# A change to a kernel

A Trainium2 kernel in raw Bass. Each change is traced through the code before it is run; then its result is given, and at the end why.

## The inputs

From the reference program:

~~~python
D_MODEL = 1024
BATCH = 1
SEQ = 256
DEPTH = 1
N_FOX_HEADS = 8
FOX_HEAD_DIM = 64
FOX_WIDTH = N_FOX_HEADS * FOX_HEAD_DIM
N_DIFF_HEADS = 4
DIFF_QK_DIM = 64
DIFF_V_DIM = 2 * DIFF_QK_DIM
DIFF_QK_WIDTH = N_DIFF_HEADS * 2 * DIFF_QK_DIM
DIFF_WIDTH = N_DIFF_HEADS * DIFF_V_DIM
MIX_WIDTH = FOX_WIDTH + DIFF_WIDTH
IN_SIZES = (FOX_WIDTH, FOX_WIDTH, FOX_WIDTH, N_FOX_HEADS,
            DIFF_QK_WIDTH, DIFF_QK_WIDTH, DIFF_WIDTH)
IN_WIDTH = sum(IN_SIZES)
IN_SPLITS = tuple(int(v) for v in np.cumsum(IN_SIZES)[:-1])
ROPE_THETA = 500000.0
ROPE_DIM = DIFF_QK_DIM // 4
D_FF = 2816
FFN_RESIDUAL_WEIGHT = 0.5
Q_BLOCK = 128
RMS_EPS = 1e-6
DEPTH_2 = 2
HEAD_DIM = 64
ROT_DIM = HEAD_DIM // 4
NORM_EPS = 1e-6
SB_HEADS = 4
NSA_HEADS = 8
NSA_GROUPS = 2
NSA_HPG = NSA_HEADS // NSA_GROUPS
NSA_CMP_LEN = 32
NSA_CMP_STRIDE = 16
NSA_CMP_HIDDEN = 2 * HEAD_DIM
NSA_SEL_LEN = 64
NSA_SEL_N = 16
NSA_WINDOW = 512
NSA_FORCED_SCORE = 1.0e4
DSA_HEADS = 4
DSA_IDX_HEADS = 8
def setup_inputs(seed=0):
    out = dict(first_inputs(seed))
    for name, value in second_inputs(seed + 1).items():
        if name != "x":
            out[name + "_2"] = value
    return out
def setup_inputs(seed=0):
    import zlib
    import numpy as np
    out = dict(_drawn_inputs(seed))
    spreads = {}
    factors = {'ffn1_post_g': 3.334,
     'mix_post_g': 3.116,
     'fox_forget_b': 8.0,
     'diff_lambda_q1': 8.0,
     'diff_subln_g': 3.782,
     'ffn2_pre_g': 4.312,
     'ffn2_post_g': 5.721,
     'ffn1_norm_2': 5.329,
     'mix_norm_2': 3.568,
     'nsa_q_norm_2': 8.0,
     'nsa_k_norm_2': 8.0,
     'nsa_cmp_pe_2': 3.966,
     'dsa_q_norm_2': 8.0,
     'dsa_k_norm_2': 8.0,
     'ffn2_norm_2': 6.838}
    for name, (base, spread) in spreads.items():
        noise = np.random.default_rng([zlib.crc32(name.encode()), seed]).standard_normal(out[name].shape)
        drawn = base * np.exp(spread * noise) if base else spread * noise
        out[name] = jnp.asarray(drawn.astype(out[name].dtype))
    for name, factor in factors.items():
        out[name] = (out[name] * factor).astype(out[name].dtype)
    return out
~~~

## The kernel

This version passes the check below. Parts that the changes do not touch are left out, as marked.

~~~python
from contextlib import ExitStack
from functools import partial
import numpy as np
import concourse.bass as bass
from concourse import mybir
F32 = mybir.dt.float32
F32R = mybir.dt.float32r
BF16 = mybir.dt.bfloat16
ALU = mybir.AluOpType
ACT = mybir.ActivationFunctionType
AX = mybir.AxisListType
P = 128
S = 256
NT = S // P
D = 1024
KC = D // P
# ... lines 17 to 19 left out
UNIT = 2048
RAW_SLOTS = 3
W_SLOTS = 4
# ... lines 23 to 31 left out
        self.eng, self.sem, self.n = eng, sem, 0
# ... lines 33 to 37 left out
def const_arrays():
    j = np.arange(P)[:, None]
    t = np.arange(P)[None, :]
    cols = {}
    cols["ident"] = np.eye(P)
    cols["cumsum"] = (j <= t) * 1.0
    cols["ones"] = np.ones((P, P))
    cols["ones_neg"] = -np.ones((P, P))
    cols["tail_neg"] = (j >= t) * -1.0
    cols["past"] = (j < t) * 1.0
    cols["causal"] = np.concatenate([(t > j) * NEG, np.zeros((P, P)), (t > j) * NEG], axis=1)
# ... lines 49 to 52 left out
    pos = np.arange(S)
    for name, dim in (("16", 16), ("8", 8)):
        c, s = rope(pos, dim)
        for nm, v in (("cos", c), ("sin", s)):
            cols[nm + name] = v.reshape(NT, P, dim // 2).transpose(1, 0, 2).reshape(P, -1)
    nc_blocks = S // 16 - 1
    c, s = rope(np.arange(nc_blocks) * 16 + 31, 16)
    for nm, v in (("coscmp", c), ("sincmp", s)):
        full = np.zeros((P, 8))
        full[:2 * nc_blocks] = np.tile(v, (2, 1))
        cols[nm] = full
    end = np.arange(nc_blocks) * 16 + 31
    vis = (end[None, None, :] <= (np.arange(NT)[None, :, None] * P + np.arange(P)[:, None, None]))
    cols["cmpvis"] = (vis * 1.0).reshape(P, -1)
    cols["cmpbias"] = ((~vis) * NEG).reshape(P, -1)
# ... lines 68 to 70 left out
    cols["headdiag"] = bd
    place, at = {}, 0
    for name, v in cols.items():
# ... lines 74 to 76 left out
    table = np.concatenate([v for v in cols.values()] + [(j >= t) * NEG, fold], axis=1).astype(np.float32)
    return table, place
def build(nc, A, place, out):
    with ExitStack() as ctx:
        sems = {}
        def sem(name):
            if name not in sems:
                sems[name] = ctx.enter_context(nc.semaphore(name))
            return sems[name]
# ... lines 86 to 88 left out
        w_hi = [sb(f"w_hi{i}", [P, UNIT], F32R) for i in range(W_SLOTS)]
        w_lo = [sb(f"w_lo{i}", [P, UNIT], F32R) for i in range(W_SLOTS)]
        aT = sb("aT", [P, 2, KC, S], F32R)
        aT_hi, aT_lo = aT[:, 0], aT[:, 1]
        act_hi = [sb(f"act_hi{i}", [P, 2, S], F32R) for i in range(2)]
        act_lo = [sb(f"act_lo{i}", [P, 2, S], F32R) for i in range(2)]
        x = sb("x", [P, NT, D])
        tmp = sb("tmp", [P, 2176])
        qk_t = sb("qk_t", [P, 16, S])
# ... lines 98 to 101 left out
        gate_or_gain = sb("gate_or_gain", [P, NT, 3 * D])
        proj = sb("proj", [P, NT, 3080])
        oT_hi, oT_lo = (sb(f"oT_{i}", [P, 4, S], F32R) for i in ("hi", "lo"))
# ... lines 105 to 107 left out
        forget_hi, forget_lo = (sb(f"forget_{i}", [P, KC * 8], F32R) for i in ("hi", "lo"))
        ps = ctx.enter_context(nc.psum_tensor("ps", [P, 8, 512], F32))
        xn = qk_t[:, 0:8, :].rearrange("p a b -> p (a b)").rearrange("p (t d) -> p t d", t=NT)
        post_gain = gate_or_gain[:, 1, 0:D]
        sg = tmp[:, 0:2 * STEP_F].rearrange("p (t f) -> p t f", t=NT)
        gate_t, up_t = (tmp[:, c:c + 2 * S].rearrange("p (f s) -> p f s", f=2) for c in (2 * S, 4 * S))
        rstd_rows = p_buf[:, :, :, :].rearrange("p a b c -> p (a b c)")[:, D:D + S]
# ... lines 115 to 130 left out
        GU_COLS = (0, STEP_F, P, STEP_F + P)
# ... lines 132 to 141 left out
        hi_ready, lo_ready, unit_used = sem("hi_ready"), sem("lo_ready"), sem("unit_used")
# ... lines 143 to 147 left out
        ss_ready, rstd_ready, x_ready = sem("ss_ready"), sem("rstd_ready"), sem("x_ready")
        tp_done, tmp_ready = sem("tp_done"), sem("tmp_ready")
        half_ready, post_scaled = sem("half_ready"), sem("post_scaled")
# ... lines 151 to 154 left out
        first_loaded, const_loaded, gain_loaded, stored = (sem("first_loaded"), sem("const_loaded"),
                                                           sem("gain_loaded"), sem("stored"))
# ... lines 157 to 161 left out
        n_x = -2 * NT
        info = []
        for ph in phases:
            ph = dict(ph)
            ph["u0"], ph["t0"], ph["x0"], ph["s0"], ph["post0"] = n_units, n_t, n_x, steps, n_post
            ph["B0"], ph["item0"], ph["block0"], ph["mix2_before"] = n_b, n_item, n_block, n_mix2
            kind = ph["kind"]
            n_b += {"ffn": 0, "mix1": 4, "mix2": 10}[kind]
            n_item += {"ffn": 0, "mix1": 8, "mix2": 9}[kind]
            n_block += {"ffn": 0, "mix1": 6, "mix2": 12}[kind]
            n_mix2 += kind == "mix2"
            ph["index"] = len(info)
            n_units += {"ffn": 3 * STEPS, "mix1": UNITS1, "mix2": UNITS2}[kind]
            n_t += 1
            n_x += 2 * NT
# ... lines 177 to 179 left out
            steps += STEPS if kind == "ffn" else 0
            ph["u_end"] = n_units
            info.append(ph)
        n_ss = 0
        for prev, ph in zip([None] + info, info + [None]):
# ... lines 185 to 192 left out
        def load(sp, n, src, slot=None):
            k = n % RAW_SLOTS if slot is None else slot
            if slot is not None or n >= RAW_SLOTS:
                sp.wait_ge(lo_ready, n - (RAW_SLOTS - 1))
            width = 1
            for w in src.shape[1:]:
                width *= w
            dst = raw[k][:, 0:width]
            if len(src.shape) == 3:
                dst = dst.rearrange("p (a b) -> p a b", a=src.shape[1])
            sp.dma_start(dst, src).then_inc(raw_loaded[k], 16)
        def split_hi(act, n, like=None, loads=None):
            k, w = (n if like is None else like) % RAW_SLOTS, (n if like is None else like) % W_SLOTS
            if like is None and n >= n_units:
                return
            act.wait_ge(raw_loaded[k], raw_count(n) if loads is None else 16 * loads)
            if like is not None or n >= W_SLOTS:
                act.wait_ge(unit_used, n - (W_SLOTS - 1))
            nc.scalar.activation(w_hi[w][:, :], raw[k][:, :], ACT.Copy).then_inc(hi_ready, 1)
        def split_lo(dve, n, like=None):
            k, w = (n if like is None else like) % RAW_SLOTS, (n if like is None else like) % W_SLOTS
            if like is None and n >= n_units:
                return
            dve.wait_ge(hi_ready, n + 1)
            nc.vector.tensor_tensor(w_lo[w][:, :], raw[k][:, :], w_hi[w][:, :].bitcast(F32), ALU.subtract)\
                .then_inc(lo_ready, 1)
        def first_half(h):
            return slice(h * UNIT // 2, (h + 1) * UNIT // 2)
        def first_piece(p):
            return slice(p * UNIT // 4, (p + 1) * UNIT // 4)
# ... lines 223 to 227 left out
        def split_piece_hi(act, p):
            act.wait_ge(edge_loaded if p < 2 else raw_loaded[0], 16)
            nc.scalar.activation(w_hi[0][:, first_piece(p)], raw[0][:, first_piece(p)], ACT.Copy)\
                .then_inc(hi_ready if p == 3 else sem("first_hi"), 1)
        def split_piece_lo(dve, p):
            wait_first_piece(dve, p, 0)
            cols = first_piece(p)
            nc.vector.tensor_tensor(w_lo[0][:, cols], raw[0][:, cols], w_hi[0][:, cols].bitcast(F32), ALU.subtract)\
                .then_inc(lo_ready if p == 3 else sem("first_lo"), 1)
        def split_second_hi(act, h):
            act.wait_ge(raw_loaded[1] if h else edge_loaded1, 16)
            nc.scalar.activation(w_hi[1][:, first_half(h)], raw[1][:, first_half(h)], ACT.Copy)\
                .then_inc(hi_ready if h else edge_hi, 1)
        def split_second_lo(dve, h):
            dve.wait_ge(hi_ready if h else edge_hi, 2 if h else 1)
            cols = first_half(h)
            nc.vector.tensor_tensor(w_lo[1][:, cols], raw[1][:, cols], w_hi[1][:, cols].bitcast(F32), ALU.subtract)\
                .then_inc(lo_ready if h else edge_lo, 1)
        sq_out = [buf[:, :, :, :].rearrange("p a b c -> p (a b c)")[:, 0:D] for buf in (p_buf, pt_buf)]
# ... lines 247 to 251 left out
        def rstd_scaled(ph, t):
            return column(32 + ph["pre_c"][t])
# ... lines 254 to 257 left out
        def wait_x(eng, ph, t, h):
# ... lines 259 to 263 left out
            else:
                eng.wait_ge(x_ready, ph["x0"] + 2 * t + h + 1)
# ... lines 266 to 269 left out
        def pool_power(pool, chain, c, second):
            if second is None:
# ... lines 272 to 280 left out
        def pool_pre(pool, chain, ph, t):
# ... lines 282 to 285 left out
            if ph["kind"] == "ffn" and ph["post"]:
                chain(nc.gpsimd.tensor_scalar(rstd_root(ph, t), rstd(ph, t), ROOT_D, None, ALU.mult))
            factor = ph["weight"] if ph["kind"] == "ffn" else SCALE
            nc.gpsimd.tensor_scalar(rstd_scaled(ph, t), rstd(ph, t), factor, None, ALU.mult).then_inc(rstd_ready, 1)
# ... lines 290 to 298 left out
        def pe_transpose_quarter(pe, q, src):
            for c in range(4):
                k = 4 * (q % 2) + c
                last = nc.tensor.transpose(tp(q)[:, c, :], src[:, q // 2, k * P:(k + 1) * P], ident)
# ... lines 303 to 318 left out
                                    ALU.subtract).then_inc(aT_ready, 1)
        def dve_aT_lo(dve, inst, t):
            for q in (2 * t, 2 * t + 1):
                dve_quarter_lo(dve, inst, q)
        def act_quarter_hi(act, inst, q):
            act.wait_ge(tmp_ready, 4 * inst + q + 1)
            nc.scalar.activation(a_quarter(aT_hi, q), tmp_quarter(q), ACT.Copy).then_inc(aT_hi_ready, 1)
        def act_transposed(act, inst, t):
            for q in (2 * t, 2 * t + 1):
                act_quarter_hi(act, inst, q)
        def wait_output(eng, ph, t, h):
            if (t, h) == (NT - 1, 1):
                eng.wait_ge(unit_used, ph["u_end"])
            else:
                eng.wait_ge(half_ready, 3 * ph["index"] + 2 * t + h + 1)
        def half(h):
            return slice(h * 512, (h + 1) * 512)
        def acc_half(t, h):
            return ps[:, 2 * t + h, :]
        def act_post(act, ph, t, h):
            c = ph["post_c"][t]
            scale = rstd_root(ph, t) if ph["kind"] == "ffn" else ROOT_D
# ... lines 341 to 350 stand in the diff
            dve.wait_ge(sem("post_squared"), 4 * ph["post0"] + 2 * t + h + 1)
            dst, gain = xn[:, t, half(h)], post_gain[:, half(h)]
            if ph["kind"] == "ffn":
                ins = nc.vector.scalar_tensor_tensor(dst, acc_half(t, h), rstd_scaled(ph, t), gain, ALU.mult, ALU.mult)
            else:
                ins = nc.vector.tensor_tensor(dst, acc_half(t, h), gain, ALU.mult)
            ins.then_inc(post_scaled, 1)
        def dve_post_residual(dve, ph, t):
            dve.wait_ge(rstd_ready, ph["post_c"][t] + 1)
            for h in range(2):
                dve.wait_ge(post_scaled, 4 * ph["post0"] + 2 * t + h + 1)
                nc.vector.scalar_tensor_tensor(x[:, t, half(h)], xn[:, t, half(h)], column(ph["post_c"][t]),
                                               x[:, t, half(h)], ALU.mult, ALU.add).then_inc(x_ready, 1)
        def act_begin(act, ph):
            act_transposed(act, ph["t0"], 0)
            for p in range(4):
                split_piece_hi(act, p)
            act_quarter_hi(act, ph["t0"], 2)
            split_second_hi(act, 0)
            act_prenorm(act, ph, 0)
            act_quarter_hi(act, ph["t0"], 3)
# ... lines 372 to 391 left out
        def act_boundary(act, prev, ph):
# ... lines 393 to 396 left out
            if ph is None:
# ... lines 398 to 403 left out
            split_hi(act, prev["u_end"] + 2)
            act_prenorm(act, ph, 0)
            act_transposed(act, ph["t0"], 1)
            split_hi(act, prev["u_end"] + 3)
            act_prenorm(act, ph, 1)
        def dve_boundary(dve, prev, ph):
# ... lines 410 to 416 left out
            if ph:
                if prev["kind"] == "mix2":
                    split_lo(dve, prev["u_end"])
                    split_lo(dve, prev["u_end"] + 1)
# ... lines 421 to 428 left out
            if ph:
                if not prev["post"]:
                    split_lo(dve, prev["u_end"] + 2)
                dve_transposed(dve, ph["t0"], 1, ph["gain"])
                dve_aT_lo(dve, ph["t0"], 1)
                if prev["post"]:
                    split_lo(dve, prev["u_end"] + 2)
                split_lo(dve, prev["u_end"] + 3)
# ... lines 437 to 441 left out
        def pe_warm(pe, n):
            for _ in range(n):
                nc.tensor.matmul(ps[:, 7, 0:S], cbf[:, 0:P], cbf[:, 0:S], start=True, stop=True)
        def pe_begin(pe, ph):
# ... lines 446 to 450 left out
            def adder(kh):
                hi, lo = (w[kh][:, :].rearrange("p (k f) -> p k f", k=KC // 2) for w in (w_hi, w_lo))
                def add(t, a, low, ks):
                    w = lo if low else hi
                    for k in ks:
                        c = kh * (KC // 2) + k
                        mm = nc.tensor.matmul(ps[:, 4 + t, :], a[:, c, t * P:(t + 1) * P], w[:, k, :],
                                              start=c == 0 and not low and a is aT_hi, stop=c == KC - 1 and low)
                    return mm
# ... lines 460 to 486 left out
            add(1, aT_hi, True, (3,)).then_inc(unit_used, 1)
# ... lines 488 to 505 left out
            add(1, aT_hi, True, (2, 3)).then_inc(unit_used, 1)
        def sp_ffn(sp, ph):
            w, u0 = A["ffn_units"][ph["ffn"]], ph["u0"]
            for i in range(2 if u0 == 0 else 0, 5 if u0 == 0 else 2):
                load(sp, u0 + i, w[i])
            with sp.Fori(2 if u0 == 0 else 1, STEPS) as s:
                for d in (-1, 0, 1):
                    load(sp, 3 * s + (u0 + d), w[bass.ds(3 * s + d, 1)].rearrange("a p f -> p (a f)"),
                         slot=(u0 + d) % RAW_SLOTS)
            load(sp, u0 + 3 * STEPS - 1, w[3 * STEPS - 1])
        def pe_gate_up_part(pe, ph, t, kh, between=None, bank=4):
            n, late = ph["u0"] + kh, kh == 0
            q = 4 * ph["t0"] + 2 * t + kh + 1
            hi, lo = (w.rearrange("p (k f) -> p k f", k=KC // 2) for w in (w_hi[n % W_SLOTS][:, :], w_lo[n % W_SLOTS][:, :]))
            dst, toks = ps[:, bank + t, :], slice(t * P, (t + 1) * P)
            pe.wait_ge(aT_hi_ready if late else aT_ready, q)
            pe.wait_ge(lo_ready, n + 1)
            for k in range(KC // 2):
# ... lines 524 to 526 left out
                nc.tensor.matmul(dst, aT_hi[:, a, toks], hi[:, k, :], start=a == 0, stop=False)
                nc.tensor.matmul(dst, aT_hi[:, a, toks], lo[:, k, :], start=False, stop=False)
                if not late:
                    last = nc.tensor.matmul(dst, aT_lo[:, a, toks], hi[:, k, :], start=False, stop=a == KC - 1)
            if late:
                pe.wait_ge(aT_ready, q)
                for k in range(KC // 2):
                    last = nc.tensor.matmul(dst, aT_lo[:, k, toks], hi[:, k, :], start=False, stop=False)
            return last
        def pe_gate_up(pe, ph, s, like, between=None, in_turn=False):
# ... lines 537 to 539 left out
            for kh in range(2):
                d = kh - 1
                pe.wait_ge(lo_ready, 3 * s + (u0 + d + 1))
                slot = (3 * like + u0 + d) % W_SLOTS
                hi, lo = (w.rearrange("p (k f) -> p k f", k=KC // 2) for w in (w_hi[slot][:, :], w_lo[slot][:, :]))
                def wide(j):
                    for k in range(KC // 2):
                        a = kh * (KC // 2) + k
                        mm = nc.tensor.matmul(gu_bank(like, j), hi[:, k, GU_COLS[j]:GU_COLS[j] + P], aT[:, :, a, :],
                                              start=a == 0, stop=a == KC - 1, skip_group_check=True)
                    return mm
                def narrow(j):
                    for k in range(KC // 2):
                        a = kh * (KC // 2) + k
                        mm = nc.tensor.matmul(gu_bank(like, j)[:, 0, :], lo[:, k, GU_COLS[j]:GU_COLS[j] + P],
                                              aT_hi[:, a, :], start=False, stop=a == KC - 1, skip_group_check=True)
                    return mm
                if kh == 0:
                    for j in range(4):
                        wide(j)
                    for j in range(4):
                        mm = narrow(j)
                elif in_turn:
# ... lines 563 to 569 left out
                    mm = narrow(3)
                else:
# ... lines 572 to 575 left out
                    mm = wide(3)
                mm.then_inc(unit_used, 1)
                if kh == 0 and between:
                    between()
        def wait_block(eng, ph, s, j):
            if j < 3:
                eng.wait_ge(gu_done, 3 * s + (3 * ph["n0"] + j + 1))
            else:
                eng.wait_ge(unit_used, 3 * s + (ph["u0"] + 1))
# ... lines 585 to 595 left out
        def pe_rows(pe, n, slot, hi_a, lo_a, banks, first, last, tiles=(0, 1), between=None, halves=None,
                    parts=(0, 1), low=None):
            pe.wait_ge(lo_ready, n + 1)
            hi, lo = (w.rearrange("p (c n) -> p c n", c=2) for w in (w_hi[slot][:, :], w_lo[slot][:, :]))
            for t in tiles:
                toks = slice(t * P, (t + 1) * P)
                for h in parts:
                    if h == 1 and between is not None:
                        between()
                    dst = ps[:, banks + 2 * t + h, :]
                    cols = slice(h * 512, (h + 1) * 512)
                    def low_part(c):
                        return nc.tensor.matmul(dst, lo_a[:, c, toks], hi[:, c, cols], start=False,
                                                stop=last and c == 1)
                    for c in range(2):
                        nc.tensor.matmul(dst, hi_a[:, c, toks], hi[:, c, cols], start=first and c == 0, stop=False)
                        nc.tensor.matmul(dst, hi_a[:, c, toks], lo[:, c, cols], start=False, stop=False)
                        if low is None or h == 1:
                            mm = low_part(c)
                    if low is not None and h == 0:
                        low()
                        for c in range(2):
                            mm = low_part(c)
                    if halves is not None and (t, h) != (NT - 1, 1):
                        mm.then_inc(halves, 1)
            return mm
        def pe_down(pe, ph, s, like, first=False):
            n, par = 3 * s + (ph["u0"] + 1), (like - 1) % 2
            pe.wait_ge(act_lo_ready, 2 * s + 2 * ph["s0"])
            if first:
                pe.wait_ge(rstd_rows_ready, ph["ffn_before"] + 1)
            for t in range(NT):
                if first and t == 1:
# ... lines 629 to 634 stand in the diff
            count, after = len(parts), next_of(ph)
            n = ph["u_end"] - count
            def transpose_next():
                if after:
                    pe_transpose_x(pe, after, 0)
            for t in range(NT):
                for i, (hi_a, lo_a) in enumerate(parts):
                    if t == 0 and before:
                        before[i]()
                    final = i == count - 1
                    if t == 1 and final and ffn_end:
                        pe.wait_ge(act_lo_ready, ffn_end)
                    if t == 1 and i == 0 and inside:
                        pe.wait_ge(sem("merged_lo_ready"), 4 * ph["mix2_before"] + 4)
                    low = None
                    if t == 0 and i % 2 == 0 and inside:
                        q = 4 * ph["mix2_before"] + i // 2 + 1
                        pe.wait_ge(sem("merged_hi_ready"), q)
                        low = partial(pe.wait_ge, sem("merged_lo_ready"), q)
# ... lines 654 to 659 stand in the diff
                    mm = pe_rows(pe, n + i, (n + i) % W_SLOTS, hi_a, lo_a, 0, first and i == 0, final, (t,), between,
                                 half_ready if final else None, low=low)
                    if t == 1:
                        mm.then_inc(unit_used, 1)
        def pe_ffn(pe, ph):
            u0, s0, last = ph["u0"], ph["s0"], STEPS - 1
            def part(kh, t, between=None):
                mm = pe_gate_up_part(pe, ph, t, kh, between)
                if t == 1:
                    mm.then_inc(unit_used, 1)
                elif kh == 1:
                    mm.then_inc(gu_t0_done, 1)
            if ph["index"] == 0:
                pe_begin(pe, ph)
            else:
                pe_enter(pe, ph, part)
            def first_acts():
                for t in range(NT):
                    pe_act_transposes(pe, ph, t)
                pe_rstd_rows(pe, ph)
            pe_gate_up(pe, ph, 1, 1, between=first_acts)
            pe_down(pe, ph, 1, 1, first=True)
# ... lines 682 to 692 left out
        def act_step(act, ph, s, like, in_loop=False, last=False):
# ... lines 694 to 701 left out
            if not in_loop and s == 0:
                wait_rstd(act, ph, 0)
                act.wait_ge(gu_t0_done, ph["ffn_before"] + 1)
                for t in range(NT):
                    if t:
                        act.wait_ge(unit_used, u0 + 2)
# ... lines 708 to 713 left out
            def hi(f):
# ... lines 715 to 717 left out
            if like == 1:
# ... lines 719 to 723 left out
                nc.scalar.activation(rstd_rows, ps[:, RSTD_BANK, 0:S], ACT.Copy).then_inc(rstd_rows_ready, 1)
# ... lines 725 to 727 left out
            hi(0)
            silu(1)
            hi(1)
            if last:
                split_hi(act, ph["u_end"] + 1)
        def dve_step(dve, ph, s, like, in_loop=False, last=False):
# ... lines 734 to 758 left out
            def lo(f):
# ... lines 760 to 763 left out
            if like == 1:
                for t in range(NT):
                    dve.wait_ge(act_hi_ready, 2 * s0 + t + 1)
                    toks = slice(t * P, (t + 1) * P)
                    nc.vector.tensor_tensor(act_lo[0][:, :, toks], act_t_psum(t), act_hi[0][:, :, toks].bitcast(F32),
# ... lines 769 to 777 left out
            lo(0)
            up(1)
            lo(1)
            if like == 1:
                split(3)
            if last:
                split(3)
                split_lo(dve, ph["u_end"] + 1)
        def run_steps(eng, ph, step, after_second=None):
# ... lines 787 to 802 left out
        def sp_cols(sp, n, w_ap, c0, w, h):
            k = slice(h * KC // 2, (h + 1) * KC // 2) if w == 512 else slice(0, KC)
            load(sp, n, w_ap.rearrange("(k p) f -> p k f", p=P)[:, k, c0:c0 + w])
        def sp_block(sp, u0, block, w_ap):
            n, c0, w = block
            for h in range(w // 256):
                sp_cols(sp, u0 + n + h, w_ap, c0, w, h)
        def sp_rows(sp, n, w_ap, i):
            load(sp, n, w_ap.rearrange("(c p) n -> p c n", p=P)[:, 2 * i:2 * i + 2, :])
        def pe_quarter(pe, ph, blocks, b, t, h, between=None):
            first, _, w = blocks[b]
            n = ph["u0"] + first + (h if w == 512 else 0)
# ... lines 815 to 817 left out
            hi, lo = (a[n % W_SLOTS][:, :].rearrange("p (k f) -> p k f", f=w) for a in (w_hi, w_lo))
            dst, toks = ps[:, t, 0:w], slice(t * P, (t + 1) * P)
            for a in range(h * KC // 2, (h + 1) * KC // 2):
                k = a % (KC // 2) if w == 512 else a
                nc.tensor.matmul(dst, aT_hi[:, a, toks], hi[:, k, :], start=a == 0, stop=False)
                nc.tensor.matmul(dst, aT_hi[:, a, toks], lo[:, k, :], start=False, stop=False)
                last = nc.tensor.matmul(dst, aT_lo[:, a, toks], hi[:, k, :], start=False, stop=a == KC - 1)
                if between is not None:
                    between(a)
            if t == 1 and (w == 512 or h == 1):
                last.then_inc(unit_used, 1)
            if t == 0 and h == 1:
                last.then_inc(proj_t0, 1)
        def pe_tile(pe, ph, blocks, b, t, between=None):
            for h in range(2):
                pe_quarter(pe, ph, blocks, b, t, h, between)
        def pe_enter_mixer(pe, ph):
            def part(kh, t, between=None):
                mm = pe_gate_up_part(pe, ph, t, kh, between, bank=0)
                if t == 1:
                    mm.then_inc(unit_used, 1)
                elif kh == 1:
                    mm.then_inc(proj_t0, 1)
# ... lines 841 to 843 left out
        def act_evac(act, ph, blocks, b, t, pieces):
            first, _, w = blocks[b]
            if t == 0:
                act.wait_ge(proj_t0, ph["block0"] + b + 1)
            else:
                act.wait_ge(unit_used, ph["u0"] + first + w // 256)
            for dst, c0, scaled in pieces:
                last = nc.scalar.activation(dst, ps[:, t, c0:c0 + dst.shape[1]], ACT.Copy,
                                            scale=(rstd_scaled if scaled else rstd)(ph, t))
            last.then_inc(proj_evac, 1)
        def pe_items(pe, st, items, bank=0):
            first = st["item"]
            for i, (srcs, dst, _) in enumerate(items):
                m = first + i - 3
# ... lines 858 to 860 left out
                for j, src in enumerate(srcs):
                    for t in range(NT):
                        c = (j * NT + t) * P
                        last = nc.tensor.transpose(ps[:, bank + i % 4, c:c + P], src[t], ident)
# ... lines 865 to 869 left out
        def evac_items(eng, st, items, parity, bank=0):
            for i, (srcs, dst, scale) in enumerate(items):
                m = st["item"] + i
                if m % 2 != parity:
                    continue
                eng.wait_ge(items_done, m + 1)
                n = len(srcs)
                src = ps[:, bank + i % 4, 0:n * S].rearrange("p (h s) -> p h s", h=n)
                if parity == 0:
                    nc.scalar.activation(dst, src, ACT.Copy, scale=scale).then_inc(item_act, 1)
                else:
                    nc.vector.tensor_scalar(dst, src, scale, None, ALU.mult).then_inc(item_dve, 1)
# ... lines 882 to 886 left out
        key_cols = (slice(0, P), slice(P, 3 * P))
        def half_rows(ap, hh):
            return ap[hh * HD:(hh + 1) * HD]
        def pe_scores(pe, q, k, bank=SCORE_BANK):
# ... lines 891 to 896 left out
        def dve_masked_max(dve, i, mask, ready, bank=SCORE_BANK):
# ... lines 898 to 903 left out
        def act_exp(act, i, sums, ready, first, done):
            for hh in range(2):
                for t in range(NT):
                    j = 2 * t + hh
                    act.wait_ge(ready, first + 2 * hh + t + 1)
# ... lines 909 to 913 left out
        def att_scores_of(pe, att, b):
            B = att["B0"] + b
# ... lines 916 to 919 left out
        def att_max_of(dve, att, b):
            B = att["B0"] + b
# ... lines 922 to 925 left out
        def att_exp_of(act, att, b):
            B = att["B0"] + b
# ... lines 928 to 930 left out
        def pe_pt(pe, att, b):
            B = att["B0"] + b
# ... lines 933 to 938 left out
        def evac_pt(eng, att, b, hh):
            B = att["B0"] + b
# ... lines 941 to 943 left out
            src, dst = ps[:, att_bank(B) + hh, 0:3 * P], pt_buf[:, B % 2, hh, :]
            if hh == 0:
                nc.scalar.activation(dst, src, ACT.Copy).then_inc(att_pt_act, 1)
            else:
                nc.vector.tensor_copy(dst, src).then_inc(att_pt_dve, 1)
        def o_psum(c):
            return ps[:, O_BANK + c % 2, 0:S]
        def pe_pv(pe, att, b):
# ... lines 952 to 956 left out
            for kt in (1, 0):
                for hh in range(2):
                    last = nc.tensor.matmul(half_rows(o_psum(c), hh)[:, kt * P:S], att["v"](b, hh, kt),
                                            pt_buf[:, B % 2, hh, kt * S:kt * S + S - kt * P],
                                            start=opens and kt == 1, stop=True, skip_group_check=True)
            last.then_inc(att_pv, 1)
        def dve_norm(dve, chain, att, b):
            B = att["B0"] + b
# ... lines 965 to 969 left out
            weight = att["weight"](chain, b)
            for hh in range(2):
                for t in range(NT):
                    p = p_buf[:, B % 2, hh, key_cols[t]]
                    nc.vector.tensor_scalar(p, p, weight[:, 2 * t + hh:2 * t + hh + 1], None, ALU.mult)\
# ... lines 975 to 978 left out
        def dve_o_lo(dve, att, c):
            dve.wait_ge(o_hi_ready, att["C0"] + c + 1)
            hi, lo = att["o"](c)
            nc.vector.tensor_tensor(lo, o_psum(c), hi.bitcast(F32), ALU.subtract).then_inc(o_lo_ready, 1)
# ... lines 983 to 1066 left out
        forget_sb = tmp[0:FH, 0:S]
        FORGET_BANK = 2
        diff_nat = gate_or_gain[:, 1, D:2 * D].rearrange("p (t d) -> p t d", t=NT)
# ... lines 1070 to 1075 left out
        fox = {"B0": 0, "C0": 0, "n": FH // 2, "pair": lambda b: (b, True), "weight": lambda chain, b: row_inv,
# ... lines 1077 to 1181 left out
        def pe_forget(pe):
            pe.wait_ge(sem("forget_split"), 1)
            hi, lo = (w[:, :].rearrange("p (k f) -> p k f", k=KC) for w in (forget_hi, forget_lo))
            dst = ps[0:FH, FORGET_BANK, 0:S]
            for k in range(KC):
                nc.tensor.matmul(dst, hi[:, k, :], aT_hi[:, k, :], start=k == 0, stop=False)
                nc.tensor.matmul(dst, lo[:, k, :], aT_hi[:, k, :], start=False, stop=False)
                last = nc.tensor.matmul(dst, hi[:, k, :], aT_lo[:, k, :], start=False, stop=k == KC - 1)
            last.then_inc(sem("forget_done"), 1)
        def pe_forget_transposes(pe):
            pe.wait_ge(sem("forget_copied"), 1)
            for t in range(NT):
                c = S + t * FH
# ... lines 1195 to 1197 left out
        def act_forget_copy(act):
            act.wait_ge(sem("forget_done"), 1)
            nc.scalar.activation(forget_sb, ps[0:FH, FORGET_BANK, 0:S], ACT.Copy).then_inc(sem("forget_copied"), 1)
        def act_forget_evac(act, ph):
            act.wait_ge(sem("forget_t_done"), 1)
            for t in range(NT):
                c = S + t * FH
# ... lines 1205 to 1230 left out
        def pe_mix1(pe, ph):
# ... lines 1232 to 1246 left out
            for h in range(FH):
                for t in range(NT):
                    for w, part in enumerate((logf_hi, logf_lo)):
                        last = nc.tensor.matmul(c_psum[:, h, t * P:S], part[:, t, h:h + 1].broadcast_to([P, P]),
                                                sums_table[:, 0:S - t * P], start=(t, w) == (0, 0), stop=True,
                                                skip_group_check=True)
# ... lines 1253 to 1274 left out
            for i in range(DH + 2):
# ... lines 1276 to 1281 left out
                elif i < 5:
# ... lines 1283 to 1285 left out
                    mm = rows(i // 2 - 1, i % 2, first=i < 4)
                    if i == 3:
                        mm.then_inc(unit_used, 1)
# ... lines 1289 to 1296 left out
            rows(1, 1, between=inside).then_inc(unit_used, 1)
# ... lines 1298 to 1302 left out
            rows(3, 0, last=True, halves=half_ready, low=lambda: pe.wait_ge(sem("sub_lo_ready"), 2))
            rows(2, 1, parts=(1,)).then_inc(unit_used, 1)
            rows(3, 1, last=True, between=lambda: pe_transpose_x(pe, next_of(ph), 0), halves=half_ready)\
                .then_inc(unit_used, 1)
# ... lines 1307 to 1440 left out
        DIN = 2752
# ... lines 1442 to 1489 left out
        SIDE_BANK, CMP_BANK = 2, 3
        def ev(name, ph):
            return sem(name), ph["mix2_before"] + 1
        def wait(eng, name, ph, times=1):
# ... lines 1494 to 1499 left out
        def attentions(ph):
# ... lines 1501 to 1503 left out
            def weight(chain, b):
# ... lines 1505 to 1523 left out
            def o(c):
                hi, lo = o_chunks(1 + c // 2)
# ... lines 1526 to 1569 left out
        def wait_branch(eng, ph, br, t, h):
            if (t, h) == (NT - 1, 1):
                eng.wait_ge(unit_used, ph["u0"] + (24, 26, 27)[br])
# ... lines 1573 to 1631 left out
        def pool_mix2_loads(pool, ph):
# ... lines 1633 to 1640 left out
            for i, src in enumerate((A["nsa_q_norm_2"][l], A["nsa_k_norm_2"][l, 1], A["nsa_k_norm_2"][l, 2],
                                     A["dsa_q_norm_2"][l], A["dsa_k_norm_2"][l])):
                pool.dma_start(head_gain[:, i, :], src.partition_broadcast(P)).then_inc(loaded, 16)
# ... lines 1644 to 1647 left out
        def pool_mix2(pool, chain, ph):
# ... lines 1649 to 1658 left out
            for t in range(NT):
                for h in range(2):
                    pool.wait_ge(sem("gated1"), 4 * ph["mix2_before"] + 2 * t + h + 1)
                    nc.gpsimd.tensor_tensor(xn[:, t, half(h)], gate_or_gain[:, t, half(h)],
                                            gate_or_gain[:, t, D + h * 512:D + (h + 1) * 512], ALU.add)\
                        .then_inc(sem("merged_ab"), 1)
        def pe_mix2(pe, ph):
# ... lines 1666 to 1671 left out
            def ix_logits(j):
                for t in range(NT):
                    for i in range(4):
                        rows_ = slice(i * IXD, (i + 1) * IXD)
# ... lines 1676 to 1678 left out
            def hidden():
                for i in range(4 * KC):
                    a, j = i // 16, i % 16
                    rows_ = slice(32 * (j % 4), 32 * (j % 4) + 32)
                    mm = nc.tensor.matmul(ps[rows_, CMP_BANK, a * P:(a + 1) * P], cmp_in[:, a, j, :],
                                          cmp_w1[:, a, j, :], start=j < 4, stop=j >= 12, tile_position=(0, 32 * (j % 4)))
                mm.then_inc(ev("hidden_parts", ph)[0], 1)
            def fold():
                wait(pe, "hidden_copied", ph)
                for a in range(2):
                    mm = nc.tensor.matmul(ps[:, CMP_BANK, 2 * P + 32 * a:2 * P + 32 * (a + 1)],
                                          cmp_parts[:, a * P:(a + 1) * P], cmp_fold, start=True, stop=True)
                mm.then_inc(ev("hidden_ready", ph)[0], 1)
# ... lines 1692 to 1742 left out
            for c in range(2):
                for kt in range(NT):
                    for hh in range(2):
                        h = 2 * c + hh
                        last = nc.tensor.matmul(half_rows(o_sb[:, c, :], hh)[:, kt * P:S],
                                                proj[:, kt, 512 + h * HD:512 + (h + 1) * HD],
                                                sb_view(pb, c)[:, hh, kt * S:kt * S + S - kt * P],
                                                start=kt == 0, stop=True, skip_group_check=True)
# ... lines 1751 to 1770 left out
            def branch(n, bank, first, last, t, rows_of=None, between=None):
                mm = pe_rows(pe, u0 + n, (u0 + n) % W_SLOTS, *o_chunks(n - 23), bank, first, last, (t,), between,
                             halves=rows_of and sem(rows_of))
                if t == 1:
                    mm.then_inc(unit_used, 1)
# ... lines 1776 to 1781 left out
            def cmp_values(c):
                wait(pe, "cmp_pt_ready", ph)
                nc.tensor.matmul(o_psum(c), v_diag.rearrange("p h d -> p (h d)")[:, c * P:(c + 1) * P], cmp_p_t,
                                 start=False, stop=True, skip_group_check=True).then_inc(sem("nsa_closed"), 1)
# ... lines 1786 to 1813 left out
            pe_last_rows(pe, ph, [a_chunks(i) for i in range(4)], first=True,
                         inside=lambda: pe_merged_transposes(pe, ph, 1))
        def act_mix2(act, chain, ph):
# ... lines 1817 to 1819 left out
            def evac(b, t):
                if b >= 6:
# ... lines 1822 to 1824 left out
                    pieces = [(gate_or_gain[:, t, c0:c0 + 512], 0, False)]
                elif b == 2:
                    pieces = [(proj[:, t, 0:256], 0, True), (proj[:, t, 256:512], 256, False)]
                elif b == 5:
                    pieces = [(proj[:, t, 2048:DIN - 512], 2048 - (DIN - 768), False)]
                else:
                    c0 = blocks2[b][1]
                    pieces = [(proj[:, t, c0:c0 + 512], 0, False)]
                act_evac(act, ph, all_blocks2, b, t, pieces)
# ... lines 1834 to 1896 left out
            for hh in range(2):
                c = slice(hh * NB, (hh + 1) * NB)
# ... lines 1899 to 1908 left out
            def beside(m, place):
# ... lines 1910 to 1920 left out
                elif m == 1:
                    wait(act, "cmp_pt", ph)
                    nc.scalar.activation(cmp_p_t, ps[0:NH * NB, CMP_BANK, 0:S], ACT.Copy)\
# ... lines 1924 to 1929 left out
            def sigmoid(br):
                g_ = gate_or_gain[:, :, br * D:(br + 1) * D]
# ... lines 1932 to 1947 left out
        def dve_mix2(dve, chain, ph):
# ... lines 1949 to 1965 left out
            def top_k(r0_, r1_):
                for r in range(r0_, r1_):
                    src = ix_score if r == 0 else ix_val
                    for t in range(NT):
                        chain(nc.vector.max(top8[t], src[:, tiles[t]]))
                    chain.wait()
                    for t in range(NT):
                        chain(nc.vector.match_replace(ix_val[:, tiles[t]], top8[t], src[:, tiles[t]], TAKEN))
# ... lines 1974 to 1989 left out
            def qk_normed(i, part, ready):
                loads, groups, first, count = part
# ... lines 1992 to 2003 left out
                rope(dve, chain, qk_nat[:, :, first:first + count, :], count, 8, const("cos16"), const("sin16"),
# ... lines 2005 to 2090 left out
            for i, (half_, tab) in enumerate(((0, cs), (1, sn), (1, cs), (0, sn))):
# ... lines 2092 to 2186 left out
            dve_merged_lo(dve, ph, 0)
            for h in range(2):
                dve_merge(dve, ph, 1, h)
            ahead(27)
            ahead(28)
            dve_merged_lo(dve, ph, 1)
        block = ctx.enter_context(nc.Block())
        @block.sync
        def _(sp):
            first_unit = A["ffn_units"][0][0]
            sp.dma_start(x[:, 0, half(0)], A["x"][0, 0:P, half(0)]).then_inc(sem("x_half_loaded"), 16)
            sp.dma_start(x[:, 0, half(1)], A["x"][0, 0:P, half(1)]).then_inc(x_loaded[0], 16)
            sp.dma_start(raw[0][:, 0:UNIT // 2], first_unit[:, 0:UNIT // 2]).then_inc(edge_loaded, 16)
            sp.dma_start(raw[0][:, UNIT // 2:UNIT], first_unit[:, UNIT // 2:UNIT]).then_inc(raw_loaded[0], 16)
            sp.dma_start(x[:, 1, :], A["x"][0, P:2 * P, :]).then_inc(x_loaded[1], 16)
            second_unit = A["ffn_units"][0][1]
            sp.dma_start(raw[1][:, 0:UNIT // 2], second_unit[:, 0:UNIT // 2]).then_inc(edge_loaded1, 16)
            sp.dma_start(raw[1][:, UNIT // 2:UNIT], second_unit[:, UNIT // 2:UNIT]).then_inc(raw_loaded[1], 16)
            for ph in info:
                if ph["kind"] == "ffn":
                    sp_ffn(sp, ph)
                elif ph["kind"] == "mix1":
# ... lines 2209 to 2219 stand in the diff
            chain(nc.gpsimd.memset(minus_half, -0.5))
            chain.wait()
            n_const = consts.shape[1]
            pool.wait_ge(hi_ready, 2)
            pool.dma_start(consts[:, P:n_const], A["const_table"][:, P:n_const]).then_inc(const_loaded, 16)
            pool.dma_start(notpast, A["const_table"][:, n_const:n_const + P]).then_inc(const_loaded, 16)
            for prev, ph in zip([None] + info, info + [None]):
                pool_boundary(pool, chain, prev, ph)
                if ph is None:
                    break
                if ph["post"]:
                    if ph["post0"] > 0:
                        wait_x(pool, ph, 1, 1)
                    pool.dma_start(post_gain, A[ph["post"]][0].partition_broadcast(P))\
                        .then_inc(gain_loaded, 16)
                after = next_of(ph)
                if after and after["kind"] == "mix1":
                    pool_mix1_loads(pool)
                if after and after["kind"] == "mix2":
                    pool_mix2_loads(pool, after)
                if ph["kind"] == "mix1":
                    pool_mix1(pool, chain, ph)
                if ph["kind"] == "mix2":
                    pool_mix2(pool, chain, ph)
        @block.tensor
        def _(pe):
            for ph in info:
                if ph["kind"] != "ffn":
                    pe.wait_ge(const_loaded, 16 * 2)
                    pe.wait_ge(sem("masks_ready"), 1)
                if ph["kind"] == "ffn":
                    pe_ffn(pe, ph)
                elif ph["kind"] == "mix1":
# ... lines 2253 to 2256 left out
        def _(act):
# ... lines 2258 to 2260 left out
            for prev, ph in zip([None] + info, info + [None]):
                if prev is None:
# ... lines 2263 to 2265 left out
                if ph is None:
                    break
                if ph["kind"] == "ffn":
                    run_steps(act, ph, act_step)
                elif ph["kind"] == "mix1":
# ... lines 2271 to 2274 left out
        def _(dve):
# ... lines 2276 to 2280 left out
            for prev, ph in zip([None] + info, info + [None]):
                if prev is None:
# ... lines 2283 to 2285 left out
                if ph is None:
                    break
                if ph["kind"] == "ffn":
                    run_steps(dve, ph, dve_step, masks if prev is None else None)
                elif ph["kind"] == "mix1":
# ... lines 2291 to 2293 left out
FFN = {"kind": "ffn", "post": None, "weight": 0.5}
PLAN = [
    {**FFN, "l": 0, "ffn": 0, "post": "ffn1_post_g", "gain": 0},
    {"kind": "mix1", "l": 0, "gain": 1, "post": "mix_post_g", "weight": 1.0},
    {**FFN, "l": 0, "ffn": 1, "post": "ffn2_post_g", "gain": 2},
]
GAINS = [("ffn1_pre_g", 0), ("mix_pre_g", 0), ("ffn2_pre_g", 0)]
for _l in range(2):
    PLAN += [
        {**FFN, "l": _l, "ffn": 2 + 2 * _l, "gain": 3 + 3 * _l},
        {"kind": "mix2", "l": _l, "gain": 4 + 3 * _l, "post": None, "weight": 1.0},
        {**FFN, "l": _l, "ffn": 3 + 2 * _l, "gain": 5 + 3 * _l},
# ... lines 2306 to 2310 left out
def pack_ffn(gate, up, down):
    gu = np.stack([gate, up]).reshape(2, 2, KC // 2, P, STEPS, STEP_F).transpose(4, 1, 3, 2, 0, 5)
    gu = gu.reshape(2 * STEPS, P, UNIT)
    dn = down.reshape(STEPS, 2, P, D).transpose(0, 2, 1, 3).reshape(STEPS, P, UNIT)
# ... lines 2315 to 2318 left out
def kernel(**inputs):
# ... lines 2320 to 2325 left out
    for i in (1, 2):
        ffn_units.append(pack_ffn(arrays.pop(f"ffn{i}_w_gate")[0], arrays.pop(f"ffn{i}_w_up")[0],
                                  arrays.pop(f"ffn{i}_w_down")[0]))
    both, down = ([arrays.pop(f"ffn{i}_w_{k}_2") for i in (1, 2)] for k in ("gu", "down"))
# ... lines 2330 to 2336 left out
    cols = np.arange(arrays["w_in_2"].shape[2])
    cols[768:1280] = 768 + head_order(HD)
    cols[2048:2072] = 2048 + head_order(3)
    arrays["w_in_2"] = np.ascontiguousarray(arrays["w_in_2"][:, :, cols])
# ... lines 2341 to 2346 left out
    A = {k: nc.dram_tensor("in_" + k, v.shape, mybir.dt.from_np(v.dtype), kind="ExternalInput").ap()
         for k, v in arrays.items()}
    out = nc.dram_tensor("out_0", (1, S, D), F32, kind="ExternalOutput").ap()
# ... lines 2350 to 2352 left out
~~~

## The check

Each version is built for the chip and then run in the instruction-level simulator with its race detector on. The run must end, and the outputs must be finite and agree with the reference within bounds. A version can fail by a data race, a semaphore race, a deadlock, NaN or inf, wrong values, a read of memory that it has not written, or a refusal by the build. The simulator fills memory that was never written with NaN and refuses most reads of bytes that still belong to an earlier tile.

## Change 1, to the kernel above

~~~diff
--- before.py
+++ after.py
@@ -341,10 +341,21 @@
             wait_output(act, ph, t, h)
             nc.scalar.activation(sq_out[t][:, half(h)], acc_half(t, h), ACT.Square, scale=scale,
                                  accum_out=second_sum(ph, t) if h else column(c)).then_inc(sem("post_squared"), 1)
+        LAST_PIECES = (slice(512, 768), slice(768, D))
         def dve_residual(dve, ph, t):
+            weight = rstd_scaled(ph, t) if ph["kind"] == "ffn" else ph["weight"]
             for h in range(2):
+                if next_of(ph) is None and (t, h) == (NT - 1, 1):
+                    for e, cols in enumerate(LAST_PIECES):
+                        if e == 0:
+                            dve.wait_ge(sem("last_rows"), 1)
+                        else:
+                            wait_output(dve, ph, t, h)
+                        src = acc_half(t, h)[:, cols.start - 512:cols.stop - 512]
+                        nc.vector.scalar_tensor_tensor(x[:, t, cols], src, weight, x[:, t, cols],
+                                                       ALU.mult, ALU.add).then_inc(x_ready, 1)
+                    continue
                 wait_output(dve, ph, t, h)
-                weight = rstd_scaled(ph, t) if ph["kind"] == "ffn" else ph["weight"]
                 nc.vector.scalar_tensor_tensor(x[:, t, half(h)], acc_half(t, h), weight, x[:, t, half(h)],
                                                ALU.mult, ALU.add).then_inc(x_ready, 1)
         def dve_post_gain(dve, ph, t, h):
@@ -629,6 +640,18 @@
                     pe.wait_ge(gu_summed, 4 * (ph["n0"] + 1) + 2)
                 mm = pe_rows(pe, n, (3 * like + ph["u0"] + 1) % W_SLOTS, act_hi[par], act_lo[par], 0, first, False, (t,))
             mm.then_inc(unit_used, 1)
+        def pe_last_pieces(pe, n, hi_a, lo_a):
+            hi, lo = (w[n % W_SLOTS][:, :].rearrange("p (c n) -> p c n", c=2) for w in (w_hi, w_lo))
+            toks = slice(P, 2 * P)
+            for e, cols in enumerate(LAST_PIECES):
+                dst = acc_half(1, 1)[:, cols.start - 512:cols.stop - 512]
+                for c in range(2):
+                    for a, w in ((hi_a, hi), (hi_a, lo), (lo_a, hi)):
+                        mm = nc.tensor.matmul(dst, a[:, c, toks], w[:, c, cols], start=False,
+                                              stop=e == 1 or (c == 1 and a is lo_a), skip_group_check=e == 1)
+                if e == 0:
+                    mm.then_inc(sem("last_rows"), 1)
+            return mm
         def next_of(ph):
             return info[ph["index"] + 1] if ph["index"] + 1 < len(info) else None
         def pe_last_rows(pe, ph, parts, first=False, before=(), ffn_end=None, inside=None):
@@ -654,6 +677,11 @@
                     late = t == 1 and final
                     if late and not ph["post"]:
                         transpose_next()
+                    if late and after is None:
+                        pe_rows(pe, n + i, (n + i) % W_SLOTS, hi_a, lo_a, 0, first and i == 0, final, (t,),
+                                parts=(0,), halves=half_ready)
+                        pe_last_pieces(pe, n + i, hi_a, lo_a).then_inc(unit_used, 1)
+                        continue
                     between = transpose_next if late and ph["post"] else None
                     if t == 0 and i == count - 2 and inside:
                         between = inside
@@ -2209,11 +2237,11 @@
                     sp_mix1(sp, ph)
                 else:
                     sp_mix2(sp, ph)
-            for t in range(NT):
-                for h in range(2):
-                    sp.wait_ge(x_ready, n_x + 2 * t + h + 1)
-                    sp.dma_start(out[0, t * P:(t + 1) * P, half(h)], x[:, t, half(h)]).then_inc(stored, 16)
-            sp.wait_ge(stored, 16 * 2 * NT)
+            pieces = [(0, half(0)), (0, half(1)), (1, half(0))] + [(1, cols) for cols in LAST_PIECES]
+            for i, (t, cols) in enumerate(pieces):
+                sp.wait_ge(x_ready, n_x + i + 1)
+                sp.dma_start(out[0, t * P:(t + 1) * P, cols], x[:, t, cols]).then_inc(stored, 16)
+            sp.wait_ge(stored, 16 * len(pieces))
         @block.gpsimd
         def _(pool):
             chain = Chain(pool, sem("pool_chain"))
~~~

### Trace

1. Hunks in order.
 - `dve_residual`: `weight` is built before the wait. For the last phase, tile 1, half 1 becomes two DVE instructions over x columns 512:768 and 768:1024, with waits on `last_rows` and `wait_output`, and two `x_ready` increments.
 - `pe_last_pieces` (new): 2 x 6 matmuls into `acc_half(1, 1)`, columns 0:256 then 256:512, with one `last_rows` increment after the first six.
 - `pe_last_rows`: when `late and after is None`, `pe_rows` runs with `parts=(0,)`, then the pieces, `unit_used` and `continue`.
 - Sync: five stores in place of four, and a final wait of 16*5 = 80.

2. Do the names resolve? `next_of` and `pe_last_pieces` are defined in `build` before the engine blocks run, and `LAST_PIECES` is in the same scope, so the sync block sees it. In `pe_last_pieces` the generator's `w` over `(w_hi, w_lo)` has its own scope, and the loop's `w` is then `hi`, `lo`, `hi`. `a is lo_a` compares two distinct arguments. `info[...]["index"]` is set for every phase, and the last phase gives `None`. Names resolve.

3. Increments of `unit_used` and `half_ready` at the end. The old path for t = 1, final, gave one `half_ready` for (1, 0), nothing on it for (1, 1), then one `unit_used`. The new path calls `pe_rows(..., (t,), parts=(0,), halves=half_ready)`: (1, 0) != (1, 1), so one `half_ready` is given. `pe_last_pieces(...).then_inc(unit_used, 1)` gives the one `unit_used`. The `continue` skips only the old `pe_rows` and its `unit_used`. Totals agree: three `half_ready` and the same `u_end`.

4. Which waits does the `continue` path keep? The `ffn_end` wait on `act_lo_ready` stands above it. `pe_rows` begins with `pe.wait_ge(lo_ready, n + 1)` for the unit, before the pieces on the same engine. `low` is set only at t == 0. The removed `between` would be `transpose_next`, which does nothing when `after` is `None`. The operands of the pieces are therefore ready.

5. Arithmetic of the pieces. The stationary operand is `a[:, c, P:2P]` and the moving operand `w[:, c, 512:768]` or `w[:, c, 768:1024]` of a [P, 2, 1024] view. The outputs are `ps[:, 3, 0:256]` and `ps[:, 3, 256:512]`. Products per c are hi*hi, hi*lo and lo*hi, as in `pe_rows`. All have `start=False`. Does an earlier part open the group? For the last ffn the final part follows earlier down units, and `pe_down(..., first=True)` opens with `start=first and c == 0` over the full 512 columns. Its bits remain set in bank 3, so both pieces add. The values are those of the old code.

6. Group flags. Piece 0 closes with `stop` at c = 1 and `lo_a`. Piece 1 passes `stop=True` every time with `skip_group_check=True`. The Trainium skill's PSUM page states that the stop flag has no observable effect on the chip, so later additions still accumulate. How the group check behind `skip_group_check` treats a 256-column stop inside a 512-column group is not printed, and the verdict does not rest on it.

7. `x_ready`. `n_x` starts at -4 and gains 4 per phase, so for N phases it is 4(N-1), the count of all earlier boundaries. In the final boundary DVE increments for (0,0), (0,1), (1,0), piece 0, piece 1, giving n_x+1 through n_x+5. Sync waits for `n_x + i + 1` with i = 0..4 over pieces in the same order. For i = 3 it waits n_x+4 and stores columns 512:768; for i = 4 it waits n_x+5 and stores 768:1024. One engine alone makes these increments in printed code. `stored` reaches 80 after five stores. The output is fully covered: 512 + 256 + 256 columns for tile 1.

8. Deadlock? PE never waits on DVE within the pieces. `last_rows` goes from 0 to 1 once, in the last phase only. DVE piece 0 waits for 1, and piece 1 waits for `unit_used` at `u_end`. Sync follows DVE. No cycle appears.

9. Operand legality. DVE has one PSUM input (`src`), an SBUF input and an SBUF output, all fp32, as in the old instruction at half the width. The fp32r matmul with 256 columns already occurs elsewhere (`pe_forget`). The weight column is merely named earlier; DVE has already used it for (0,0), (0,1) and (1,0) of this phase, though the tile 1 column is first read at (1,0), which is unchanged.

10. Now the overlap in time. `mm.then_inc(sem("last_rows"), 1)` fires when piece 0's sixth matmul completes. PE then continues at once with six matmuls of piece 1 into `ps[:, 3, 256:512]`. DVE, released by `dve.wait_ge(sem("last_rows"), 1)`, reads `ps[:, 3, 0:256]`. Are the bytes disjoint? Yes: bytes 0:1024 against 1024:2048 of the 2 KiB bank. Is the bank the same? `acc_half(1, 1)` is `ps[:, 2*1 + 1, :]`, bank 3, and both sides cover all 128 partitions, hence the same bank in all four quadrants.

11. Does anything order piece 1's matmuls against that read? PE has no wait between e = 0 and e = 1, and DVE's `wait_output` (`unit_used >= u_end`) comes only before its second read. Nothing orders them. The Trainium skill's PSUM page says a TensorE write and a VectorE read of one bank and quadrant at once raise `PSUM_COLLISION`, disjoint columns included, with wrong data for the reader, and asks for a semaphore guard by bank.

12. Did the old form keep the bank boundary? `half_ready` was given once per complete 512-column bank: DVE read bank 2 while PE wrote bank 3. `dve_post_gain` likewise waits on `post_squared`, so ACT leaves the bank before DVE reads it. The new semaphore is the first point in these printed tail lines that hands over half a bank while PE keeps writing the other half.

13. Can timing hide it? Six matmuls of 256 columns are queued behind piece 0 with all operands ready, and DVE has only the (1, 0) residual ahead of its read. An overlap is the very effect of the split, unless DVE runs late. No line forces that.

14. Ranking. Counts, coverage, values and progress all close. The one fault is the unordered access to PSUM bank 3 by PE (columns 256:512) and DVE (columns 0:256). The remaining doubt is whether the detector judges PSUM by bank or by byte; by byte, the version would pass. The forecast is a data race of the bank-conflict kind.

Verdict before the run: it fails with a data race (chance of passing: 36 in 100).

### Result

The version failed with a data race.

~~~text
PsumBankConflict: PSUM bank conflict (core 0): DVE READ(ps) and the earlier PE WRITE(ps) both use PSUM bank 3, partitions 0-31, and nothing orders them: the earlier instruction is PE instruction #8645 and engine DVE is only synchronized with PE instructions through #8639.
Prior Instruction I-8633 :  PE Matmult out=[dt.float32@ps_set+1792:[[4096, 128], [1, 256]]] in=[dt.float32r@w_hi3_set+1792:[[2048, 128], [1, 256]], dt.float32r@act_lo0_set+384:[[512, 128], [1, 128]]] start_tensor_calc=False stop_tensor_calc=True tile_size=(128, 128) tile_position=(0, 0)  update:S[unit_used]++1
Current Instruction I-14636 : DVE TensorScalarPtr wait:S[last_rows]>=1 out=[dt.float32@x_set+1536:[[2048, 128], [1, 256]]] in=[dt.float32@ps_set+1536:[[4096, 128], [1, 256]], dt.float32@stats_set+55:[[96, 128], [1, 1]], dt.float32@x_set+1536:[[2048, 128], [1, 256]]] op0=AluOpType.mult reverse0=False op1=AluOpType.add reverse1=False apply_transpose=False is_tensor_scalar_addr=False is_scalar_tensor_tensor=True is_tensor_tensor_scan=False negate_second_output=False  update:S[x_ready]++1
~~~

## Trying a fix

Steps 10 and 11 found it. PE #8645 (I-8633, updating `unit_used`) is piece 1's last matmul; DVE I-14636, released by `last_rows`, is synchronized through #8639, six matmuls earlier. Piece 1 must wait for that read's `x_ready`: all its sums sit in bank 3.

~~~diff
--- before.py
+++ after.py
@@ -645,4 +645,6 @@
             toks = slice(P, 2 * P)
             for e, cols in enumerate(LAST_PIECES):
+                if e == 1:
+                    pe.wait_ge(x_ready, n_x + 2 * NT)
                 dst = acc_half(1, 1)[:, cols.start - 512:cols.stop - 512]
                 for c in range(2):
~~~

The fourth final `x_ready` increment, n_x+4, is DVE's read of piece 0, so piece 1 writes bank 3 only afterwards; `unit_used` already orders the second read. The five stores stay. The new risk is a cycle, but DVE needs only `last_rows` and three `half_ready` increments, all issued before PE's wait, and message #8639 shows no dependence on piece 1. The split group flags remain a small doubt. Chance of passing: 88 in 100.

The patched version passed the check.

The passing run bears out the missing order on PSUM bank 3; the patched version was not run on a chip. The patch cures the fault and keeps both pieces and the five stores, but gives up overlapping DVE's first read with piece 1's matmuls. "Piece 1 must wait" is too strong: its products could go to another bank and be added separately. "DVE needs only" rests partly on left-out `dve_boundary` lines.

## Why change 1 failed

The rule that decides, from the message and the Trainium skill's PSUM page, goes by bank and 32-partition quadrant. Before the change, `wait_output` held DVE's read of this last bank until `unit_used` reached `u_end`, after every matmul into it. A chip would be harmed when the two overlap: that page measured error 1004 and wrong data for the reader, disjoint columns included. This kernel on a chip: not run.

The trace in hindsight. Steps 10 and 11 decided it.

Step 4 is false in "The removed `between` would be `transpose_next`": `between` takes that value only with `ph["post"]`, and the printed trailing ffn entry has post `None`, so it is `None`. Step 9 is loose in "DVE has already used it for (0,0), (0,1) and (1,0)": `rstd_scaled(ph, t)` differs by tile, and its last clause rightly says that the tile 1 column is first read at (1,0).

Step 5's account of how bank 3 was opened rested partly on left-out calls. The failing result settles step 14's doubt: the detector judges by bank. The patched version keeps step 6's group flags and passed, so the check accepts them there.

To carry over. When a finished PSUM result is handed over in smaller pieces, check that the producer's next writes fall in another bank (or quadrant), not just in other columns, or that a wait orders them before or after the read.
